# A change to a kernel

A Trainium2 kernel in raw Bass. Each change is traced through the code before it is run; then its result is given, and at the end why.

## The inputs

From the reference program:

~~~python
D_MODEL = 1024
BATCH = 1
SEQ = 256
DEPTH = 2
CTX_LEN = 256
GRID_W = 64
N_EVEN = (DEPTH + 1) // 2
N_ODD = DEPTH // 2
DEEPNORM_ALPHA = (2.0 * DEPTH) ** 0.25
DEEPNORM_BETA = (8.0 * DEPTH) ** -0.25
LN_EPS = 1e-5
RMS_EPS = 1e-6
N_MOD = 9
D_FF = 2816
MACARON_WEIGHT = 0.5
GDN_HEADS = 4
GDN_HEAD_DIM = 128
GDN_WIDTH = GDN_HEADS * GDN_HEAD_DIM
GDN_CONV = 5
GDN_CHUNK = 64
CONV_CH = D_MODEL // 2
CONV_WIDTH = 31
EVEN_SPLITS = (3 * GDN_WIDTH, 4 * GDN_WIDTH, 4 * GDN_WIDTH + 4 * GDN_HEADS)
EVEN_IN = 4 * GDN_WIDTH + 4 * GDN_HEADS + 2 * CONV_CH
EVEN_OUT = GDN_WIDTH + CONV_CH
ATT_HEADS = 8
ATT_KV_HEADS = 2
ATT_GROUP = ATT_HEADS // ATT_KV_HEADS
ATT_HEAD_DIM = 128
ATT_BLOCK = 128
ROPE_THETA = 10000.0
ODD_IN = (ATT_HEADS + 2 * ATT_KV_HEADS) * ATT_HEAD_DIM
ODD_OUT = ATT_HEADS * ATT_HEAD_DIM
HEAD_DIM = 64
A_HEADS = 8
B_HEADS = 8
M_HEADS = 4
M_HEAD_DIM = 128
BRANCH_WIDTH = 512
N_BRANCH = 3
MOBA_BLOCK = 256
MOBA_TOPK = 3
IDX_HEADS = 8
IDX_DIM = 64
def setup_inputs(seed=0):
    out = dict(first_inputs(seed))
    for name, value in second_inputs(seed + 1).items():
        if name != "x":
            out[name + "_2"] = value
    return out
def setup_inputs(seed=0):
    import zlib
    import numpy as np
    out = dict(_drawn_inputs(seed))
    spreads = {}
    factors = {'ctx': 4.92,
     'ada_b': 4.662,
     'gdn_a_log': 4.968,
     'gdn_dt_bias': 3.319,
     'gdn_out_norm': 8.0,
     'cf_dw_bias': 8.0,
     'cf_ln_g': 8.0,
     'cf_ln_b': 8.0,
     'attn_q_norm': 8.0,
     'attn_k_norm': 8.0,
     'norm_g_2': 4.277,
     'mem_norm_g_2': 8.0,
     'final_g_2': 2.722}
    for name, (base, spread) in spreads.items():
        noise = np.random.default_rng([zlib.crc32(name.encode()), seed]).standard_normal(out[name].shape)
        drawn = base * np.exp(spread * noise) if base else spread * noise
        out[name] = __import__('jax').numpy.asarray(drawn.astype(out[name].dtype))
    for name, factor in factors.items():
        out[name] = (out[name] * factor).astype(out[name].dtype)
    return out
~~~

## The kernel

This version passes the check below. Parts that the changes do not touch are left out, as marked.

~~~python
from contextlib import ExitStack
import numpy as np
import concourse.bass as bass
from concourse import mybir
F32 = mybir.dt.float32
F32R = mybir.dt.float32r
ALU = mybir.AluOpType
ACTF = mybir.ActivationFunctionType
AXX = mybir.AxisListType.X
MUL, ADD, SUB = ALU.mult, ALU.add, ALU.subtract
D, T, L = 1024, 512, 256
KD = D // 128
DFF = 2816
KF = DFF // 128
ALPHA = 4.0 ** 0.25
CH = 1024
NSLOT = 3
NFIRST = 16
NSPL = 4
HC = CH // 2
# ... lines 21 to 63 left out
def constant_list():
# ... lines 65 to 77 left out
        up = same & ((r // b) % 2 == 0) & ((c // b) % 2 == 1)
# ... lines 79 to 102 left out
    C, S, R = np.ones((128, L)), np.zeros((128, L)), np.zeros((128, 128))
# ... lines 104 to 139 left out
        self.at, self.total, self.sems = {}, {}, {}
    def sig(self, *key, by=None, also=None, n=1):
        name = by or SEMAPHORE.get(key[0], key[0])
        self.total[name] = self.total.get(name, 0) + n
        for k in (key, also):
            if k:
                self.at[k] = (name, self.total[name])
        return self.sems.get(name), n
    def done(self, *key):
        name, value = self.at[key] if self.sems else (None, 0)
        return self.sems.get(name), value
# ... lines 151 to 159 left out
    def wait_ge(self, sem, value):
        if sem is not None and self.seen.get(sem.name, 0) < value:
            self.seen[sem.name] = value
            self.eng.wait_ge(sem, value)
    def all(self, steps, done):
        for key in steps:
            self.wait_ge(*done(*key))
class Rot:
    def __init__(self, bufs):
        self.bufs, self.free, self.i = bufs, [[] for _ in bufs], -1
    def get(self):
        n = len(self.bufs)
        self.i = next(i % n for i in range(self.i + 1, self.i + 1 + n) if self.free[i % n] is not None)
        free, self.free[self.i] = self.free[self.i], None
        return self.bufs[self.i], free, self.i
    def give(self, i, *steps):
        self.free[i] = list(steps)
def halves(n):
    return [(0, 0, 256), (1, 256, 512)] if n == T else [(0, 0, n)]
def build(nc, nch, W, PRM, CST, XT, MT, OUT, stage="all"):
    ctx = ExitStack()
    with ctx:
# ... lines 182 to 185 left out
        X = sb("X", KD * T)
# ... lines 187 to 199 left out
        at = {}
# ... lines 201 to 205 left out
        def P(name, a=0, b=None):
            t, o, w = at[name]
            return t[:, o + a:o + (w if b is None else b)]
# ... lines 209 to 218 left out
        Xt = [X[:, k * T:(k + 1) * T] for k in range(KD)]
        MX = [X[:, k * T + 256:(k + 1) * T] for k in range(KD)]
        XM = [(R(k * T, T), R((KD + k) * T, T)) for k in range(KD)]
        wk = [work[:, 512 * i:512 * i + 512] for i in range(9)]
        accS, accQ, w_mean, w_rstd = wk[5:9]
        id64 = P("id64")
        QK = [B(16624 + i * 512, 512) for i in range(8)]
        V = [B(8192 + i * 512, 512) for i in range(4)]
# ... lines 227 to 238 left out
        S = [B(18672 + d * 512, 512) for d in range(2)]
# ... lines 240 to 246 left out
        def sm(n):
# ... lines 248 to 254 stand in the diff
        egl = colG.rearrange("p (d h c) -> p d h c", d=2, h=4)
        mods = [sm(144).rearrange("p (i m s) -> p i m s", i=9, s=2) for _ in range(2)]
# ... lines 257 to 259 left out
        sig, done = signals.sig, signals.done
        tiles, side, ends, kinds, split_halves, split_at = [], [], set(), [], [], {}
        CUT = ("cut",)
        def order():
            small_at[0] = small_top
            pos = {"h": -1, "s": 0, "off": HC, "raw": False, "unsplit": False, "pool": False, "auto": None, "a": 0, "n": 0}
# ... lines 266 to 271 stand in the diff
            gens, later = [], []
            def new():
                pos["n"] += 1
                return pos["n"]
# ... lines 276 to 299 left out
            def tile_of(name, idx, c0):
                return lambda k: [(name, idx, 128 * k, 128, c0, 128, 0)]
# ... lines 302 to 323 left out
            def linear(key, w, src, n):
                bank, free, bi = banks.get()
                for k, (hi, lo, need) in enumerate(src):
                    tile = yield from take(w(k))
                    yield "linear", key, bank, free, k, len(src), tile, (hi, lo), need, n
                    if k % 4 == 3 and pos["auto"]:
                        i, steps, of = pos["auto"]
                        pos["auto"] = i + 1, steps, of
                        if (i + 1) * steps // of > i * steps // of:
# ... lines 333 to 349 stand in the diff
                    tile = yield from take([(name, idx, 128 * k, 128, c0, w, 0)], w)
                    yield "by_token", key, [b[0][:, 0:w] for b in both], sum((b[1] for b in both), []), k, tile, xs, src[k]
# ... lines 352 to 357 left out
            def dual(raw, hi, lo, need, eng="pool"):
# ... lines 359 to 361 left out
            def spread(n, col, need):
                b, free, bi = banks.get()
# ... lines 364 to 374 stand in the diff
                nb = n // 128
                yield "root", u, col[:, 0:nb], b[:, 0:nb], scale, eps, [("colsum", u)] + cfree
                banks.give(bi, ("sd", u))
                yield "inverse", u, col[:, 8:8 + nb], col[:, 0:nb]
            def root_spread(n, c):
                u, b, bi, col, cfree, ci = c
# ... lines 381 to 383 left out
            class Sums:
# ... lines 385 to 407 left out
                def finish(self, count, eps):
                    n, nb = self.n, self.n // 128
                    if not self.both:
                        c = yield from columns(n, [(accQ, self.q), (accS, self.p)])
# ... lines 412 to 421 stand in the diff
                    yield "inverse", u, col[:, 8:8 + nb], col[:, 4:4 + nb]
# ... lines 423 to 496 left out
            def gate_cols(l, i, half):
                gt = sm(16).rearrange("p (m s) -> p m s", s=2)
                u = new()
                n = conditions(l, i)
# ... lines 501 to 511 stand in the diff
                u = new()
                xs, ms = [("xs", u, k) for k in range(KD)], []
                yield "ln_sub", u, 0, n, mean[0], [mean[1]] + sums.q
                for k in range(KD):
# ... lines 516 to 534 left out
                    sqs.give(mi, t)
                    ms.append([t])
# ... lines 537 to 544 stand in the diff
                l, j = f // 2, f % 2
                H = [(R(2 * KD * T + m * n, n), R(2 * KD * T + (KF + m) * n, n)) for m in range(KF)]
                hs = []
                if early:
                    slots = Rot([B(2 * KD * T + (KF + m) * T, T) for m in range(KF - 4, KF)])
# ... lines 550 to 567 stand in the diff
                    banks.give(iu, ("glu", f, m))
                    h = yield from dual(t[:, 0:n], H[m][0], H[m][1], [("glu", f, m)])
                    tmps.give(i, h)
# ... lines 571 to 576 stand in the diff
                        slots.give(i, ("up", f, KF - 1))
                    gens.append(ada_vec(late, slots))
                    pos["auto"] = 0, KD * len(late) + 2, 4 * KD + 4
                gate = yield from gate_cols(l, 2 + 6 * j, 0.5)
# ... lines 581 to 646 left out
            def even_mixer(xs, ms):
                f0 = [("down", 0, KD - 1), pos["colsum"]]
# ... lines 649 to 657 stand in the diff
                cgen, padded = conformer(), set()
# ... lines 659 to 661 left out
                def qkv(m, r=None):
# ... lines 663 to 675 stand in the diff
                        yield "conv_glu", m, g, bg, bv, free
                        banks.give(gi, ("glu_s", m))
                        banks.give(vi, ("glu_y", m))
                        tmps.give(i, ("glu_y", m))
                        padded.add(m)
                    return gate_half
                def z_of(m):
                    b, bi = yield from linear(("z", m), tile_of("even_w_in", (0,), 1536 + 128 * m), src, T)
                    yield "z_silu", m, b, f0
# ... lines 685 to 691 stand in the diff
                        normed.append(m)
# ... lines 693 to 703 stand in the diff
                banks.give(bi, ("ca",))
# ... lines 705 to 881 left out
                def out_tile(k):
                    return lambda i: tile_of("even_w_out", (0,), 128 * k)((i + 4) % 8)
                gate = yield from gate_cols(0, 5, 1.0)
                sums = Sums(T, need=fm)
# ... lines 886 to 892 stand in the diff
                nxt = yield from norm_cols("ln_g01", "ln_b01", 0, 6, 7)
                return (yield from layer_norm(T, sums, "ln_g01", "ln_b01", nxt, XM))
            def attend(items, PB, PT):
                def scores(it):
# ... lines 897 to 899 left out
                    st, sfree, si = stats.get()
# ... lines 901 to 961 left out
            def odd_mixer(xs, ms):
                yield from flush()
                f0 = [("down", 2, KD - 1), pos["colsum"]]
                Q = [B(8192 + h * 256, 256) for h in range(8)]
                K = [B(10240 + h * 512, 512) for h in range(2)]
                VK = [B(11264 + k * 256, 256) for k in range(4)]
                O = [(R(12288 + h * 256, 256), R(14336 + h * 256, 256)) for h in range(8)]
                PB = Rot([B(16384 + i * 512, 512) for i in range(3)])
                PT = Rot([B(17920 + i * 512, 512) for i in range(3)])
# ... lines 971 to 979 stand in the diff
                    u2 = f"head{m}"
                    def stats_():
                        c = yield from columns(n, [(sq, [("sq", u)])])
                        sqs.give(i, ("colsum", c[0]))
                        yield from root(n, c, 1.0 / 128, "eps6")
                        later.append(lambda: product(c))
                    def product(c):
                        b2, key, i2 = yield from root_spread(n, c)
                        r, rfree, ri = tmps.get()
                        raw, wfree, wi_ = raws.get()
                        yield "head_unit", u2, n, r[:, 0:n], b2[:, 0:n], [key] + rfree, raw[:, 0:n], b[:, 0:n], g, wfree + f0
                        banks.give(i2, ("hu_r", u2))
                        banks.give(bi, ("hu", u2))
                        tmps.give(ri, ("hu", u2))
                        rest = []
                        if n > L:
                            yield "head_rest", u2, dst[:, L:n], raw[:, L:n], f0
# ... lines 997 to 1004 stand in the diff
                xs4 = [(i * 128, i * 128 + 128) for i in range(4)]
# ... lines 1006 to 1011 left out
                def items():
                    for h in range(8):
                        for i in range(2):
                            def sink(o, t, h=h, i=i):
                                hi, lo = (x[:, i * 128:(i + 1) * 128] for x in O[h])
# ... lines 1017 to 1022 left out
                tO = {}
# ... lines 1024 to 1030 stand in the diff
                        yield from memory_keys(0, h - 3, srcm, f0)
                        yield from pump()
                    yield from headnorm(h, 256, "qn", Q[h])
                    yield from pump()
                yield from flush()
                yield from memory_values(0, srcm, f0, pump)
# ... lines 1037 to 1042 stand in the diff
                    yield from residual(("attn_out", k), b, bi, k, L, gate, sums, xs[k])
                nxt = yield from norm_cols("ln_g11", "ln_b11", 1, 6, 7)
                return (yield from layer_norm(L, sums, "ln_g11", "ln_b11", nxt, XM))
            def odd_values(xs4, src, VK, need):
                both = [banks.get() for _ in range(4)]
                for k in range(KD):
                    tile = yield from take([("attn_w_in", (0,), 128 * k, 128, 1280, 256, 0)], 256)
# ... lines 1050 to 1055 left out
            def second_block(xs, tsum):
# ... lines 1057 to 1069 left out
                for l in range(2):
# ... lines 1071 to 1207 left out
                    for m in range(KD):
                        acc, afree, ai = sqs.get()
# ... lines 1210 to 1216 left out
                        x = yield from dual(acc, *MG[m], [("merge", l, m, 2)] + fmg)
# ... lines 1218 to 1224 stand in the diff
                        banks.give(bi, ("x2", l, k))
# ... lines 1226 to 1230 left out
            ms = []
            G, Bc = (sm(16).rearrange("p (m s) -> p m s", s=2) for _ in range(2))
            pos["unsplit"] = "half"
            for e in range(2):
# ... lines 1235 to 1238 left out
                for k in range(4 * e, 4 * e + 4):
                    m, mfree, mi = sqs.get()
                    yield "first_mod", k, m, G, Bc, [("cols", f"first{e}")] + mfree
# ... lines 1242 to 1248 stand in the diff
            xs, ms = yield from even_mixer(xs, ms)
            for i in range(2):
                accs.free[i] = accs.free[i] + [("cfn", 3), ("wk", 3, 1)]
            xs, ms = yield from ffn(1, T, xs, ms, ("ln_g02", "ln_b02"), ("ln_g02", "ln_b02", 1, 0, 1), todo[12:19], todo[19:22], [("so", 7)])
            xs, ms = yield from ffn(2, T, xs, ms, ("ln_g10", "ln_b10"), ("ln_g10", "ln_b10", 1, 3, 4), todo[22:28], todo[28:32], [("down", 1, KD - 1)])
            xs, ms = yield from odd_mixer(xs, ms)
            xs, tsum = yield from ffn(3, L, xs, ms, ("ln_g12", "ln_b12"), None)
# ... lines 1256 to 1258 left out
        for _ in order():
# ... lines 1260 to 1324 left out
        def tensor_program(pe, w):
# ... lines 1326 to 1338 left out
            def linear(key, bank, free, k, nk, tile, x, need, n):
                if k == 0:
                    w.all(free, done)
                w.all(need, done)
                hi, lo = weights(tile)
                out = bank[:, 0:n]
                pe.matmul(out, hi, x[0], start=k == 0, stop=False)
                pe.matmul(out, hi, x[1], start=False, stop=False)
                finish(pe.matmul(out, lo, x[0], start=False, stop=k == nk - 1), tile, key if k == nk - 1 else None)
# ... lines 1348 to 1376 left out
            def ada_turn(l, gs, row, bank, free):
                w.wait_ge(*done("prm"))
                w.wait_ge(*done("ada_row", l, gs[-1]))
# ... lines 1380 to 1383 left out
            def ada_sum(l, g, acc, conds, bank, free):
# ... lines 1385 to 1387 left out
                for q in range(4):
# ... lines 1389 to 1402 stand in the diff
                for t in range(n // 128):
# ... lines 1404 to 1607 left out
        def scalar_program(act, w):
# ... lines 1609 to 1619 left out
            def dual(u, raw, hi, lo, need, eng):
                w.all(need, done)
                act.activation(hi, raw, ACTF.Copy).then_inc(*sig("dhi", u))
            def evacuate(key, out, b, need):
                w.all(need, done)
                act.activation(out, b, ACTF.Copy).then_inc(*sig("evac", *key))
            def ada_row(l, g, j, row, bank, rfree):
# ... lines 1627 to 1630 left out
                act.activation(row[rows, :], bank[rows, :], ACTF.Copy).then_inc(*sig("ada_row", l, g))
            def square(u, sq, ap, need):
                w.all(need, done)
                act.activation(sq, ap, ACTF.Square).then_inc(*sig("sq", u))
            def root(u, out, b, scale, eps, need):
                w.all(need, done)
                act.activation(out, b, ACTF.Sqrt, scale=scale, bias=P(eps)).then_inc(*sig("sd", u))
# ... lines 1638 to 1648 stand in the diff
                act.activation(t, bg, ACTF.Silu).then_inc(*sig("silu", f, m))
            def ln_mod(u, k, n, m, G, Bc, need):
                if n == T:
                    w.wait_ge(*done("ln_mul", u, k))
                    w.all(need, done)
                    act.activation(m[:, L:T], Xt[k][:, L:T], ACTF.Identity, scale=G[:, k, 1:2], bias=Bc[:, k, 1:2]).then_inc(*sig("ln_m1", u, k))
            def ln_out(u, k, n, g, b):
                if k % 2 == 0:
# ... lines 1657 to 1668 stand in the diff
                act.activation(R1[64:128, :], bab[64:128, :], ACTF.Sigmoid).then_inc(*sig("beta"))
            def gates_exp():
                w.wait_ge(*done("g_z"))
# ... lines 1672 to 1682 stand in the diff
            def conv_glu(m, g, bg, bv, free):
                w.wait_ge(*done("glu_g", m))
                w.all(free, done)
                act.activation(g, bg, ACTF.Sigmoid).then_inc(*sig("glu_s", m))
            def z_silu(m, b, f0):
# ... lines 1688 to 1690 left out
            def tail_columns(b, free):
# ... lines 1692 to 1699 left out
            def decay(h, d, b, taken):
                E = lane[h % 2][d][2]
# ... lines 1702 to 1755 left out
            def scores(u, it, b, free, p, pfree, st, sfree):
# ... lines 1757 to 1761 left out
                for i in range(nq):
                    ins = act.activation(p[:, i * nk:(i + 1) * nk], src[:, i * nk:(i + 1) * nk], ACTF.Exp,
                                         bias=st[:, 2 + i:3 + i], scale=it["scale"], accum_out=st[:, 4 + i:5 + i])
                ins.then_inc(*sig("exp", u))
            def probs_turn(u, it, b, free, p, pt, ptfree):
                w.wait_ge(*done("pt", u))
                w.all(ptfree, done)
                act.activation(pt, b, ACTF.Copy).then_inc(*sig("ptc", u))
            def gated(l, piece, m, dst, b, fn, need):
                w.wait_ge(*done("proj", l, piece, m))
                w.all(need, done)
                act.activation(dst, b, fn).then_inc(*sig("gated", l, piece, m))
            def index_head(l, h, q, k, b, need, rl, rfree, IDX):
                w.wait_ge(*done("idx_mm", l, h))
# ... lines 1776 to 1783 stand in the diff
                w.wait_ge(*done("prm"))
# ... lines 1785 to 1809 left out
                    dve.tensor_tensor(lo_half(h), raw_half(h), hi_half(h), SUB).then_inc(*sig("lo", h, by="lo_dve"))
# ... lines 1811 to 1833 left out
            def ada_mod(l, g, conds, bank):
                w.wait_ge(*done("ada_t", l, g))
                dve.tensor_tensor(md[l][:, 8 * g:8 * g + 8].rearrange("p (a s) -> p a s", s=2)[:, :, 0:conds],
                                  bank[:, 0:8].rearrange("p (a s) -> p a s", s=2)[:, :, 0:conds],
                                  P(f"ada_b{l}", 4 * g, 4 * g + 4).unsqueeze(2).broadcast_to([128, 4, conds]), ADD).then_inc(*sig("mod", l, g))
            def acc_dve(u, dst, src, copy, need):
# ... lines 1840 to 1853 stand in the diff
            def inverse(u, out, v):
# ... lines 1855 to 1868 left out
                dve.tensor_tensor(G, G, gg, MUL).then_inc(*sig("cols", u))
# ... lines 1870 to 1880 stand in the diff
                dve.tensor_tensor(t, t, bu, MUL).then_inc(*sig("glu", f, m))
            def first_mod(k, m, G, Bc, need):
# ... lines 1883 to 1886 left out
                ins.then_inc(*sig("first_mod", k))
# ... lines 1888 to 1896 left out
            def ln_mod(u, k, n, m, G, Bc, need):
# ... lines 1898 to 1903 stand in the diff
                    w.wait_ge(*done("ln_mul", u, k))
                    dve.tensor_scalar(x, x, P(g, k, k + 1), P(b, k, k + 1), MUL, ADD).then_inc(*sig("xs", u, k, by="xs_dve"))
            xr, mr, er, zr, z2, pr = (x[0:64, :] for x in gate_tmp[0:6])
            def gates_in(bab, f0):
                w.wait_ge(*done("ab"))
                w.all(f0, done)
                dve.tensor_scalar(xr, bab[0:64, :], P("dtb")[0:64], None, ADD).then_inc(*sig("gate_x"))
            def gates_exp():
# ... lines 1912 to 1937 left out
            def gates_scan():
# ... lines 1939 to 1945 left out
                dve.tensor_scalar(pr, pr, nega[0:64], -1.0, MUL, MUL).then_inc(*sig("g_log"))
# ... lines 1947 to 1951 left out
                dve.tensor_tensor_scan(R1[0:32, :], gate_tmp[6][0:32, :], pr[0:32, :], 0.0, MUL, ADD).then_inc(*sig("scan_f"))
            def gates_back():
                dve.tensor_tensor_scan(R1[32:64, ::-1], gate_tmp[6][32:64, :], pr[32:64, ::-1], 0.0, MUL, ADD).then_inc(*sig("scan_b"))
            def gates_rest():
                R1c, R2c = (x.rearrange("p (c i) -> p c i", i=64) for x in (R1, R2))
                w.wait_ge(*done("scan_f"))
# ... lines 1958 to 1964 stand in the diff
                link(dve.tensor_scalar(a3, cp[:, :, 0:256], P("conv", 5 * m, 5 * m + 1), None, MUL))
                for j in range(1, 5):
                    linked()
                    ins = dve.scalar_tensor_tensor(a3, cp[:, :, j:j + 256], P("conv", 5 * m + j, 5 * m + j + 1), a3, MUL, ADD)
                    if j < 4:
                        link(ins)
                ins.then_inc(*sig("conv", m))
            def qk_unit(m, r, key):
                w.wait_ge(*done(*key))
                w.wait_ge(*done("qkv", m))
                dve.tensor_tensor(QK[m], QK[m], r, MUL).then_inc(*sig("qk", m))
            def conv_glu(m, g, bg, bv, free):
                w.wait_ge(*done("glu_s", m))
                w.wait_ge(*done("glu_v", m))
# ... lines 1979 to 2018 left out
            def decayed(h, d, bG):
                E = lane[h % 2][d][2]
                w.wait_ge(*done("de", h, d))
                w.wait_ge(*done("gram", h))
                dve.tensor_tensor(AT[d][h], four(E), four(bG[:, 0:256]), MUL).then_inc(*sig("at", h, d))
# ... lines 2024 to 2033 left out
            def level_u(h, d, lv, b, free):
                TU = lane[h % 2][d][1]
# ... lines 2036 to 2119 left out
                dve.tensor_scalar(nb, mx, -it["scale"], None, MUL).then_inc(*sig("nmax", u))
# ... lines 2121 to 2139 left out
                dve.tensor_scalar(wi, b[:, 0:16], 8 ** -0.5, 0.125, MUL, MUL).then_inc(*sig("wi", l))
# ... lines 2141 to 2170 left out
            def merge(l, m, n, acc, t, b, mix, need):
# ... lines 2172 to 2179 left out
                dve.tensor_tensor(acc, acc, t, ADD).then_inc(*sig("merge", l, m, n))
            def add_x(l, k, b):
                x = Xt[k][:, 0:L]
                w.wait_ge(*done("w_out", l, k))
                dve.tensor_tensor(x, x, b, ADD).then_inc(*sig("x2", l, k))
            def final(k, r, key):
                x = Xt[k][:, 0:L]
                w.wait_ge(*done(*key))
# ... lines 2188 to 2194 stand in the diff
        def gpsimd_program(pool, w):
            def tables():
                w.wait_ge(*done("prm"))
                w.wait_ge(*done("cst"))
            def split(h, use):
                if use and split_at[h] % 2:
                    w.wait_ge(*done("hi", h))
                    pool.tensor_tensor(lo_half(h), raw_half(h), hi_half(h), SUB).then_inc(*sig("lo", h, by="lo_pool"))
            def dual(u, raw, hi, lo, need, eng):
                if eng == "pool":
                    w.wait_ge(*done("dhi", u))
                    pool.tensor_tensor(lo, raw, hi, SUB).then_inc(*sig("dlo", u, by="dlo_pool"))
# ... lines 2207 to 2216 left out
            def decay(h, d, b, taken):
                E = lane[h % 2][d][2]
# ... lines 2219 to 2296 left out
        for name, idx, r0, nr, c0, ncol, at in parts:
# ... lines 2298 to 2316 left out
~~~

## The check

Each version is built for the chip and then run in the instruction-level simulator with its race detector on. The run must end, and the outputs must be finite and agree with the reference within bounds. A version can fail by a data race, a semaphore race, a deadlock, NaN or inf, wrong values, a read of memory that it has not written, or a refusal by the build. The simulator fills memory that was never written with NaN and refuses most reads of bytes that still belong to an earlier tile. The race detector takes semaphore waits and drains, with what follows from them, as order. Queue order serves between TensorE's matmuls and transposes, except in the row-tile case below; on another engine it does not order a compute instruction's write after an earlier compute instruction's read, whatever the distance. It also counts as data races, when nothing orders them, two engines on one PSUM bank and 32-partition quadrant, reads included; two matmuls from different row tiles of one tiling mode into one bank and quadrant; and two Pool instructions in which different Q7 cores both read or both write the same 16 partitions, the cores being counted from each operand's start partition. A wait on an engine's compute instruction covers its earlier compute instructions. Most reads of SBUF or PSUM bytes last written under another tensor's name are refused, padding included.

## Change 1, to the kernel above

~~~diff
--- before.py
+++ after.py
@@ -248,7 +248,7 @@
             small_at[0] += n
             assert small_at[0] <= 980
             return small[:, small_at[0] - n:small_at[0]]
-        nega, colA, colT, colB, colG, wi, mx8, cs = (sm(n) for n in (1, 64, 32, 32, 64, 16, 16, 16))
+        nega, scratch, colA, colT, colB, colG, wi, mx8, cs = (sm(n) for n in (1, 1, 64, 32, 32, 64, 16, 16, 16))
         cA4 = colA.rearrange("p (t q h) -> p t q h", t=4, q=4)
         cT4 = colT.rearrange("p (t q h) -> p t q h", t=4, q=2)
         cB4 = colB.rearrange("p (t q h) -> p t q h", t=4, q=2)
@@ -266,6 +266,7 @@
             banks, tmps, sqs = Rot(PS), Rot(wk[0:3]), Rot(wk[3:5])
             cols_ = Rot([sm(16) for _ in range(4)])
             stats = Rot([sm(8) for _ in range(4)])
+            ga, ba = sm(8), sm(8)
             arows = Rot([arow[:, 0:512], arow[:, 512:1024]])
             accs = Rot([(wk[7], wk[8]), (arow[:, 0:512], arow[:, 512:1024])])
             accs.give(1, ("ada_t", 0, 0), ("ada_t", 0, 1))
@@ -333,17 +334,18 @@
                             yield from pump()
                 yield from run_later()
                 return bank, bi
-            def pair(key0, key1, w0, w1, src, n, between=None):
-                both = [banks.get() for _ in range(2)]
+            def side_by_side(keys, ws, src, n, between=None):
+                all_ = [banks.get() for _ in keys]
+                ns = n if isinstance(n, tuple) else (n,) * len(keys)
                 for k in range(len(src)):
                     if between:
                         yield from between(k)
                     hi, lo, need = src[k]
-                    for (bank, free, bi), key, w in zip(both, (key0, key1), (w0, w1)):
+                    for (bank, free, bi), key, w, n in zip(all_, keys, ws, ns):
                         tile = yield from take(w(k))
-                        yield "linear", key, bank, free, k, len(src), tile, (hi, lo), need, n
+                        yield "linear", key, bank, free, k, len(src), tile, (hi[:, 0:n], lo[:, 0:n]), need, n
                 yield from run_later()
-                return [(bank, bi) for bank, _, bi in both]
+                return [(bank, bi) for bank, _, bi in all_]
             def by_token(key, name, idx, c0, w, xs, src, out, need, between=None):
                 both = [banks.get() for _ in range(len(xs))]
                 for k in range(KD):
@@ -364,11 +366,11 @@
                 u = new()
                 yield "spread", u, b, col, n, need + free
                 return b, ("spread", u), bi
-            def columns(n, squares, plain=()):
+            def columns(n, squares):
                 b, free, bi = banks.get()
                 col, cfree, ci = cols_.get()
                 u = new()
-                yield "colsum", u, b, squares, plain, n, free
+                yield "colsum", u, b, squares, n, free
                 return u, b, bi, col, cfree, ci
             def root(n, c, scale, eps):
                 u, b, bi, col, cfree, ci = c
@@ -412,10 +414,14 @@
                         pos["colsum"] = ("colsum", c[0])
                         yield from root(n, c, 1.0 / count, eps)
                         return (yield from root_spread(n, c))
-                    c = yield from columns(n, [(accQ, self.q)], [(accS, self.s)])
+                    bs, sfree, si = banks.get()
+                    us = new()
+                    yield "colsum", us, bs, [(accS, self.s)], n, sfree
+                    c = yield from columns(n, [(accQ, self.q)])
                     u, b, bi, col, cfree, ci = c
                     pos["colsum"] = ("colsum", u)
-                    yield "moments", u, b, col, nb, count, cfree
+                    yield "moments", u, us, bs, b, col, nb, count, cfree
+                    banks.give(si, ("ln_mean", u))
                     banks.give(bi, ("ln_var", u))
                     yield "deviation", u, col[:, 4:4 + nb], eps, ("ln_pos", u)
                     mean = yield from spread(n, col[:, 0:nb], [("ln_mean", u)])
@@ -501,11 +507,9 @@
                 yield "gate_cols", u, gt[:, :, 0:n], mods[l][:, i, :, 0:n], half, mod_ready(l, i)
                 return gt, ("gatec", u)
             def residual(key, bank, bi, k, n, gate, sums, xneed):
-                t, free, i = tmps.get()
                 u = new()
-                yield "residual", u, k, n, t, bank, gate[0], [key, gate[1]] + free, xneed
-                banks.give(bi, ("res_t", u))
-                tmps.give(i, ("res_x", u))
+                yield "residual", u, k, n, bank, gate[0], [key, gate[1]], xneed
+                banks.give(bi, ("res_x", u))
                 yield from sums.add(Xt[k][:, 0:n], [("res_x", u)], k == KD - 1)
             def layer_norm(n, sums, g, b, nxt, out):
                 mean, r = yield from sums.finish(D, "eps5")
@@ -537,8 +541,9 @@
                 if nxt is None:
                     return [[x] for x in xs], following
                 def update():
+                    yield "alpha_cols", u, ga, ba, g, b
                     for k in range(KD):
-                        yield "ln_update", u, k, n, g, b
+                        yield "ln_update", u, k, n, ga, ba
                 later.append(update)
                 return [[x] for x in xs], ms
             def ffn(f, n, xs, ms, ln, nxt, early=(), late=(), free=()):
@@ -550,18 +555,22 @@
                     for i in range(4):
                         slots.give(i, *free)
                     gens.append(ada_vec(early, slots))
-                    pos["auto"] = 0, KD * len(early) + 2, 4 * (KF - 7)
+                    pos["auto"] = 0, KD * len(early) + 2, 4 * (KF - 8)
                 src = [(XM[k][0][:, 0:n], XM[k][1][:, 0:n], ms[k]) for k in range(KD)]
+                def gate_up(m):
+                    return [("gate", f, m), ("up", f, m)], [tile_of("ffn_w_gu", (l, j), at + 128 * m) for at in (0, DFF)]
+                (k0, w0), (k1, w1) = gate_up(0), gate_up(1)
+                first = yield from side_by_side(k0 + k1, w0 + w1, src, n)
                 for m in range(KF):
                     if m == KF - 4:
                         pos["auto"] = None
                         yield from drain()
-                    wg, wu = tile_of("ffn_w_gu", (l, j), 128 * m), tile_of("ffn_w_gu", (l, j), DFF + 128 * m)
-                    if m:
-                        bg, ig = yield from linear(("gate", f, m), wg, src, n)
-                        bu, iu = yield from linear(("up", f, m), wu, src, n)
+                    if m < 2:
+                        (bg, ig), (bu, iu) = first[2 * m:2 * m + 2]
                     else:
-                        (bg, ig), (bu, iu) = yield from pair(("gate", f, m), ("up", f, m), wg, wu, src, n)
+                        (kg, ku), (wg, wu) = gate_up(m)
+                        bg, ig = yield from linear(kg, wg, src, n)
+                        bu, iu = yield from linear(ku, wu, src, n)
                     t, free, i = tmps.get()
                     yield "glu", f, m, t[:, 0:n], bg[:, 0:n], bu[:, 0:n], free
                     banks.give(ig, ("silu", f, m))
@@ -571,6 +580,7 @@
                     hs.append(h)
                 if f == 0:
                     yield "tables",
+                yield "sqrt_table",
                 if late:
                     slots = Rot([B(i * T, T) for i in range(4)])
                     for i in range(4):
@@ -649,9 +659,10 @@
                 CP = Rot([two(B(26864 + i * 520, 520)) for i in range(2)])
                 yield "pads", CP.bufs, f0
                 src = [(XM[k][0], XM[k][1], ms[k]) for k in range(KD)]
-                (bab, iab), first = yield from pair(
-                    ("ab",), ("qkv_mm", 0), lambda k: [("even_w_in", (0,), 128 * k, 128, 2048 + 4 * r, 4, 32 * r) for r in range(4)],
-                    tile_of("even_w_in", (0,), 0), src, T)
+                (bab, iab), first, first_v, second = yield from side_by_side(
+                    [("ab",), ("qkv_mm", 0), ("glu_v", 0), ("qkv_mm", 4)],
+                    [lambda k: [("even_w_in", (0,), 128 * k, 128, 2048 + 4 * r, 4, 32 * r) for r in range(4)],
+                     tile_of("even_w_in", (0,), 0), tile_of("even_w_in", (0,), 2064), tile_of("even_w_in", (0,), 512)], src, T)
                 yield "gates_in", bab, f0
                 banks.give(iab, ("gate_x",), ("beta",))
                 chain_ = gate_chain()
@@ -663,13 +674,20 @@
                     b, bi = r or (yield from linear(("qkv_mm", m), tile_of("even_w_in", (0,), 128 * m), src, T))
                     cp, free, ci = CP.get()
                     ac, afree, ai = tmps.get()
-                    yield "short_conv", m, cp, ci, b, free, ac, afree, (QK + V)[m], f0
+                    yield "short_conv", m, cp, ci, b, free, ac, afree
                     banks.give(bi, ("conv_in", m))
                     CP.give(ci, ("conv", m))
-                    tmps.give(ai, ("qkv", m))
+                    yield from conv_silu()
+                    silu.append((m, ac, ai))
                     yield from advance(chain_)
-                def glu_of(m):
-                    bv, vi = yield from linear(("glu_v", m), tile_of("even_w_in", (0,), 2064 + 128 * m), src, T)
+                silu = []
+                def conv_silu():
+                    while silu:
+                        m, ac, ai = silu.pop()
+                        yield "conv_silu", m, ac, (QK + V)[m], f0
+                        tmps.give(ai, ("qkv", m))
+                def glu_of(m, r=None):
+                    bv, vi = r or (yield from linear(("glu_v", m), tile_of("even_w_in", (0,), 2064 + 128 * m), src, T))
                     def gate_half():
                         bg, gi = yield from linear(("glu_g", m), tile_of("even_w_in", (0,), 2576 + 128 * m), src, T)
                         g, free, i = tmps.get()
@@ -685,7 +703,7 @@
                     banks.give(bi, ("sz", m))
                 half, normed = None, []
                 for n, m in enumerate((0, 4, 1, 5, 2, 6, 3, 7, 8, 9, 10, 11)):
-                    yield from qkv(m, first if n == 0 else None)
+                    yield from qkv(m, (first, second)[n] if n < 2 else None)
                     if normed:
                         yield from l2norm(normed.pop(0))
                     if m < 8:
@@ -693,11 +711,12 @@
                     if n >= 8:
                         yield from z_of(n - 8)
                     elif n % 2 == 0:
-                        half = yield from glu_of(n // 2)
+                        half = yield from glu_of(n // 2, None if n else first_v)
                     else:
                         yield from half()
                     if len(padded) > 1:
                         yield from cstep(3)
+                yield from conv_silu()
                 yield from flush()
                 b, free, bi = banks.get()
                 yield "gate_columns", b, free
@@ -886,7 +905,7 @@
                 both = None
                 for k in range(KD):
                     if k == 0:
-                        both = yield from pair(("out", 0), ("out", 1), out_tile(0), out_tile(1), srcs, T, heads)
+                        both = yield from side_by_side([("out", 0), ("out", 1)], [out_tile(0), out_tile(1)], srcs, T, heads)
                         cols_.give(hi, ("hscale", 1))
                     b, bi = both[k] if k < 2 else (yield from linear(("out", k), out_tile(k), srcs, T))
                     yield from residual(("out", k), b, bi, k, T, gate, sums, xs[k])
@@ -971,9 +990,9 @@
                 raws = Rot([B(19456 + i * 512, 512) for i in range(3)])
                 MN = [(R(23808 + i * 256, 256), R(25856 + i * 256, 256)) for i in range(8)]
                 yield "load_memory", xs[KD - 1]
-                def headnorm(m, n, g, dst):
-                    b, bi = yield from linear(("attn_in", m), tile_of("attn_w_in", (0,), 128 * m),
-                                              [(XM[k][0][:, 0:n], XM[k][1][:, 0:n], ms[k]) for k in range(KD)], n)
+                def headnorm(m, n, g, dst, r=None):
+                    b, bi = r or (yield from linear(("attn_in", m), tile_of("attn_w_in", (0,), 128 * m),
+                                                    [(XM[k][0][:, 0:n], XM[k][1][:, 0:n], ms[k]) for k in range(KD)], n))
                     sq, free, i = sqs.get()
                     u = new()
                     yield "square", u, sq[:, 0:n], b[:, 0:n], [("attn_in", m)] + free
@@ -997,8 +1016,10 @@
                             rest = [("hrest", u2)]
                         rope(raw, [("hu", u2)], ("rotT", "ropeC", "ropeS"), dst, f0, lambda t: raws.give(wi_, t, *rest), u2)
                     later.append(stats_)
+                first, first_q = yield from side_by_side([("attn_in", 8), ("attn_in", 0)], [tile_of("attn_w_in", (0,), 128 * m) for m in (8, 0)],
+                                                         [(XM[k][0], XM[k][1], ms[k]) for k in range(KD)], (T, L))
                 for h in range(2):
-                    yield from headnorm(8 + h, T, "kn", K[h])
+                    yield from headnorm(8 + h, T, "kn", K[h], None if h else first)
                 sums = Sums(L, both=False, need=f0)
                 for k in range(KD):
                     yield from sums.add(MX[k], [("m",)], k == KD - 1)
@@ -1024,7 +1045,7 @@
                 gens.append(attend(items(), PB, PT))
                 srcm = []
                 for h, ks in ((0, (0, 1)), (1, (2, 3, 4)), (2, (5, 6, 7))):
-                    yield from headnorm(h, 256, "qn", Q[h])
+                    yield from headnorm(h, 256, "qn", Q[h], None if h else first_q)
                     srcm.extend((yield from scaled_memory(0, MN, f0, ks)))
                 for h in range(3, 8):
                     if h < 7:
@@ -1037,6 +1058,7 @@
                 yield from drain()
                 gate = yield from gate_cols(1, 5, 1.0)
                 sums = Sums(L, need=[pos["colsum"]])
+                yield "sqrt_table",
                 srcs = [(*O[h], [tO[h, 0], tO[h, 1]]) for h in range(8)]
                 for k in range(KD):
                     b, bi = yield from linear(("attn_out", k), tile_of("attn_w_out", (0,), 128 * k), srcs, L)
@@ -1218,7 +1240,7 @@
                         sqs.give(ai, x)
                         t_mg.append(x)
                     tsum = Sums(L, both=False, need=[pos["colsum"]])
-                    nxs = []
+                    yield "sqrt_table",
                     for k in range(KD):
                         b, bi = yield from linear(("w_out", l, k), tile_of("w_out_2", (l,), 128 * k), [(*MG[m], [t_mg[m]]) for m in range(KD)], L)
                         yield "add_x", l, k, b[:, 0:L]
@@ -1242,7 +1264,11 @@
                     t = yield from dual(m, *XM[k], [("first_mod", k)])
                     sqs.give(mi, t)
                     ms.append([t])
-            xs = [[("x", k // 4)] for k in range(KD)]
+            xs = [[("x_scaled", k)] for k in range(KD)]
+            def first_scale():
+                for k in range(KD):
+                    yield "first_scale", k
+            later.append(first_scale)
             pos["unsplit"] = False
             todo = [(0, g, 2) for g in range(4, 18)] + [(1, g, 2 if g < 10 else 1) for g in range(18)]
             xs, ms = yield from ffn(0, T, xs, ms, ("ln_g00", "ln_b00"), ("ln_g00", "ln_b00", 0, 3, 4), todo[0:8], todo[8:12], [("ada", 0, 3)])
@@ -1389,14 +1415,13 @@
                     for s in range(conds):
                         ins = pe.matmul(bank[:, 2 * q + s:2 * q + s + 1], acc[s][:, 128 * q:128 * q + 128], P("ones")[:, 0:1], start=True, stop=True)
                 ins.then_inc(*sig("ada_t", l, g))
-            def colsum(u, b, squares, plain, n, free):
+            def colsum(u, b, squares, n, free):
                 w.wait_ge(*done("cst"))
                 w.all(free, done)
-                for at_, lst in ((4, plain), (0, squares)):
-                    for t in range(n // 128 if lst else 0):
-                        for i, (ap, need) in enumerate(lst):
-                            w.all(need, done)
-                            ins = pe.matmul(b[:, at_ + t:at_ + t + 1], ap[:, 128 * t:128 * t + 128], P("ones")[:, 0:1], start=i == 0, stop=i == len(lst) - 1)
+                for t in range(n // 128):
+                    for i, (ap, need) in enumerate(squares):
+                        w.all(need, done)
+                        ins = pe.matmul(b[:, t:t + 1], ap[:, 128 * t:128 * t + 128], P("ones")[:, 0:1], start=i == 0, stop=i == len(squares) - 1)
                 ins.then_inc(*sig("colsum", u))
             def spread(u, b, col, n, need):
                 w.all(need, done)
@@ -1638,11 +1663,11 @@
             def deviation(u, v, eps, key):
                 w.wait_ge(*done(*key))
                 act.activation(v, v, ACTF.Sqrt, bias=P(eps)).then_inc(*sig("sd", u))
-            def residual(u, k, n, t, bank, gt, need, xneed):
-                w.all(need, done)
-                for s, a, b in halves(n):
-                    ins = act.activation(t[:, a:b], bank[:, a:b], ACTF.Copy, scale=gt[:, k, s:s + 1])
-                ins.then_inc(*sig("res_t", u))
+            def sqrt_table():
+                act.activation(scratch, P("eps5"), ACTF.Sqrt)
+            def first_scale(k):
+                w.wait_ge(*done("first_mod", k))
+                act.activation(Xt[k], Xt[k], ACTF.Copy, scale=ALPHA).then_inc(*sig("x_scaled", k))
             def glu(f, m, t, bg, bu, free):
                 w.wait_ge(*done("gate", f, m))
                 w.all(free, done)
@@ -1657,12 +1682,13 @@
                     w.wait_ge(*done("ln_mul", u, k))
                     x = Xt[k][:, 0:n]
                     act.activation(x, x, ACTF.Identity, scale=P(g, k, k + 1), bias=P(b, k, k + 1)).then_inc(*sig("xs", u, k, by="xs_act"))
-            def ln_update(u, k, n, g, b):
+            def ln_update(u, k, n, ga, ba):
+                w.wait_ge(*done("alpha", u))
                 w.wait_ge(*done("ln_m0", u, k))
                 if n == T:
                     w.wait_ge(*done("ln_m1", u, k))
                 x = Xt[k][:, 0:n]
-                act.activation(x, x, ACTF.Identity, scale=P(g, k, k + 1), bias=P(b, k, k + 1)).then_inc(*sig("xs", u, k, by="xs_act"))
+                act.activation(x, x, ACTF.Identity, scale=ga[:, k:k + 1], bias=ba[:, k:k + 1]).then_inc(*sig("xs", u, k, by="xs_act"))
             def gates_in(bab, f0):
                 w.wait_ge(*done("ab"))
                 w.all(f0, done)
@@ -1672,11 +1698,12 @@
                 act.activation(gate_tmp[2][0:64, :], gate_tmp[3][0:64, :], ACTF.Exp).then_inc(*sig("g_e"))
             def gates_ratio():
                 act.activation(nega[0:64], P("alog")[0:64], ACTF.Exp).then_inc(*sig("g_a"))
-            def short_conv(m, cp, ci, b, free, ac, afree, dst, f0):
+            def short_conv(m, cp, ci, b, free, ac, afree):
                 w.wait_ge(*done("qkv_mm", m))
                 w.wait_ge(*done("pad", ci))
                 w.all(free, done)
                 act.activation(cp[:, :, 2:258], two(b), ACTF.Copy).then_inc(*sig("conv_in", m))
+            def conv_silu(m, ac, dst, f0):
                 w.wait_ge(*done("conv", m))
                 w.all(f0, done)
                 act.activation(dst, ac, ACTF.Silu).then_inc(*sig("qkv", m))
@@ -1776,8 +1803,8 @@
                 w.all(rfree, done)
                 act.activation(rl, b, ACTF.Relu).then_inc(*sig("relu", l, h))
             run({f.__name__: f for f in (
-                tables, start, split, dual, evacuate, ada_row, square, root, deviation, residual, glu, ln_mod, ln_out, ln_update,
-                gates_in, gates_exp, gates_ratio, short_conv, conv_glu, z_silu, tail_columns, turn_kv, decay, unit_turn, q_decay,
+                tables, start, split, dual, evacuate, ada_row, square, root, deviation, sqrt_table, first_scale, glu, ln_mod, ln_out, ln_update,
+                gates_in, gates_exp, gates_ratio, short_conv, conv_silu, conv_glu, z_silu, tail_columns, turn_kv, decay, unit_turn, q_decay,
                 u_values, w_keys, tail_keys, scan_out, head_squares, conformer_silu, head_root, head_unit, scores, probs_turn, gated, index_head)})
         def vector_program(dve, w):
             def tables():
@@ -1840,14 +1867,15 @@
                 w.all(need, done)
                 ins = dve.tensor_copy(dst, src) if copy else dve.tensor_tensor(dst, dst, src, ADD)
                 ins.then_inc(*sig("acc", u, by="acc_dve"))
-            def moments(u, b, col, nb, count, cfree):
+            def moments(u, us, bs, b, col, nb, count, cfree):
                 m, v = col[:, 0:nb], col[:, 4:4 + nb]
-                w.wait_ge(*done("colsum", u))
+                w.wait_ge(*done("colsum", us))
                 w.all(cfree, done)
-                dve.tensor_scalar(m, b[:, 4:4 + nb], 1.0 / count, None, MUL).then_inc(*sig("ln_mean", u))
+                dve.tensor_scalar(m, bs[:, 0:nb], 1.0 / count, None, MUL).then_inc(*sig("ln_mean", u))
                 w.wait_ge(*done("ln_mean", u))
                 link(dve.tensor_tensor(v, m, m, MUL))
                 linked()
+                w.wait_ge(*done("colsum", u))
                 dve.scalar_tensor_tensor(v, b[:, 0:nb], 1.0 / count, v, MUL, SUB).then_inc(*sig("ln_var", u))
                 w.wait_ge(*done("ln_var", u))
                 dve.tensor_scalar(v, v, 0.0, None, ALU.max).then_inc(*sig("ln_pos", u))
@@ -1870,11 +1898,13 @@
             def gate_cols(u, gt, mod, half, need):
                 w.all(need, done)
                 dve.tensor_scalar(gt, mod, half, None, MUL).then_inc(*sig("gatec", u))
-            def residual(u, k, n, t, bank, gt, need, xneed):
-                x = Xt[k][:, 0:n]
-                w.wait_ge(*done("res_t", u))
+            def residual(u, k, n, bank, gt, need, xneed):
+                w.all(need, done)
                 w.all(xneed, done)
-                dve.scalar_tensor_tensor(x, x, ALPHA, t[:, 0:n], MUL, ADD).then_inc(*sig("res_x", u))
+                for s, a, b in halves(n):
+                    x = Xt[k][:, a:b]
+                    ins = dve.scalar_tensor_tensor(x, bank[:, a:b], gt[:, k, s:s + 1], x, MUL, ADD)
+                ins.then_inc(*sig("res_x", u))
             def glu(f, m, t, bg, bu, free):
                 w.wait_ge(*done("silu", f, m))
                 w.wait_ge(*done("up", f, m))
@@ -1898,6 +1928,9 @@
                 w.wait_ge(*done("ln_mul", u, k))
                 w.all(need, done)
                 dve.tensor_scalar(m[:, 0:L], Xt[k][:, 0:L], G[:, k, 0:1], Bc[:, k, 0:1], MUL, ADD).then_inc(*sig("ln_m0", u, k))
+            def alpha_cols(u, ga, ba, g, b):
+                dve.tensor_scalar(ga, P(g), ALPHA, None, MUL)
+                dve.tensor_scalar(ba, P(b), ALPHA, None, MUL).then_inc(*sig("alpha", u))
             def ln_out(u, k, n, g, b):
                 if k % 2:
                     x = Xt[k][:, 0:n]
@@ -1958,7 +1991,7 @@
                 dve.tensor_tensor(R2c[0:32], R1c[0:32, :, 63:64].broadcast_to([32, 8, 64]), R1c[0:32], SUB)
                 w.wait_ge(*done("scan_b"))
                 dve.tensor_tensor(R2c[32:64], R1c[32:64, :, 0:1].broadcast_to([32, 8, 64]), R1c[32:64], SUB).then_inc(*sig("r2", also=("gates_done",)))
-            def short_conv(m, cp, ci, b, free, ac, afree, dst, f0):
+            def short_conv(m, cp, ci, b, free, ac, afree):
                 a3 = two(ac)
                 w.wait_ge(*done("conv_in", m))
                 w.all(afree, done)
@@ -2188,7 +2221,7 @@
                 dve.scalar_tensor_tensor(x, x, P("fin_g", k, k + 1), r, MUL, MUL).then_inc(*sig("final", k))
             run({f.__name__: f for f in (
                 tables, start, split, dual, ada_turn, ada_vec, ada_mod, acc_dve, moments, inverse, norm_cols, gate_cols, residual, glu, first_mod, ln_sub, ln_mul,
-                ln_mod, ln_out, gates_in, gates_exp, gates_ratio, gates_series0, gates_series1, gates_series2, gates_scan, gates_back,
+                ln_mod, alpha_cols, ln_out, gates_in, gates_exp, gates_ratio, gates_series0, gates_series1, gates_series2, gates_scan, gates_back,
                 gates_rest, short_conv, qk_unit, conv_glu, conformer, conformer_moments, gate_columns, tail_columns, decay, decayed, unit,
                 level_p, level_u, scale_u, scan_v, scan_s, scan_out, scan_own, head_root, head_scale, head_out, mem_unit, mem_scale, head_unit, scores,
                 rope, rms_scale, index_weights, index_head, top8, select, gate_out, merge, add_x, final)})
~~~

### Trace

1. Hunks, in order.
- `scratch`: one new column of `small`; the later column buffers move by one.
- `ga, ba`: two 8-column buffers.
- `pair` becomes `side_by_side`: any number of banks, with a width per key.
- `columns`/`colsum` lose `plain`; `finish` takes a second bank `bs`.
- `residual` drops its `tmps` buffer and its ScalarE half.
- `update` yields `alpha_cols` first.
- `ffn` runs m = 0 and 1 over four banks; `pos["auto"]` is rescaled; `sqrt_table` is added.
- `even_mixer`: four banks side by side, `conv_silu` split off and delayed.
- `odd_mixer`: `first_q` computed early.
- `second_block`: `nxs` removed. Start: `first_scale`, semaphore `x_scaled`.
- Engine programs follow these, with `alpha` new and `res_t` gone.

2. Columns. `small_at` grows by 1 + 8 + 8 = 17 under `assert small_at[0] <= 980`. Several `sm` calls lie in lines left out, so the total cannot be formed. The shift of one fp32 column keeps 4-byte alignment.

3. `side_by_side`. With n = T and four keys, `ns` is (512,)*4, made before the inner loop rebinds `n`. Trip k = 0 takes four tiles and issues three matmuls per bank; the wait on `free` stands under `k == 0`, once per bank. Trip k = 7 passes the key to `finish`, since `k == nk - 1`. For `(T, L)`, key ("attn_in", 8) gets 512 columns and ("attn_in", 0) gets `hi[:, 0:256]`, which is what `headnorm(0, 256, ...)` built for itself. Each bank holds its own group, so no `first_mm` of one group clears another's bits; the Trainium skill's PSUM page makes the bank and quadrant the unit of clearing.

4. Can the bank rotation run dry? `Rot.get` fails if every `free` is None. In `ffn` four banks are held at the start, and m = 0 and m = 1 each return two through `("silu", f, m)` and the glu. In `even_mixer`, `iab` returns after `gates_in`, first returns at `conv_in`, `first_v` and second within the first two trips. In `odd_mixer`, `first_q` is held across both K heads and `odd_values`, which takes four. Two head banks plus four plus one is seven, and a spread bank makes eight. Whether a flush comes in between, and how many banks `PS` has, is left out. A risk is noted, not shown.

5. `pos["auto"]`. A `linear` of eight k fires at k = 3 and 7, so four per m. Formerly m = 1..17 gave 68 ticks against 60; now m = 2..17 gives 64 against 56. The margin of eight is kept, and `drain()` at m = 18 finishes the rest.

6. `moments`. TensorE sums accS into `bs` under `us`, then accQ into `b` under `u`. VectorE waits `done("colsum", us)`, reads `bs[:, 0:nb]` and signals `ln_mean`; it waits `done("colsum", u)` before reading `b`. The bank `bs` returns on `("ln_mean", u)`, its only reader. Could VectorE read `bs` while TensorE writes `b`? Those are different banks. Does `pos["colsum"] = ("colsum", u)` still protect accS? The `us` matmuls precede `u` on TensorE and a wait on `u` covers them. Old columns 4.. now lie at 0.. of another bank, and the reads were moved to match. The values are unchanged.

7. `residual`. VectorE computes bank*gate + x from `dve.scalar_tensor_tensor(x, bank[:, a:b], gt[:, k, s:s + 1], x, MUL, ADD)`: one PSUM tensor input, one SBUF tensor, a pointer scalar. The skill's PSUM page allows one tensor input from PSUM, so the operands are legal. It waits `need` (matmul key and `gatec`) and `xneed`. The two halves are disjoint and the increment is on the second. The bank returns on `res_x`, after its only reader. `res_t` was named in `residual` alone and left with it.

8. Is x multiplied by ALPHA exactly once before each residual? For ffn 0, `first_scale` does it and `xs` is `("x_scaled", k)`. For the even mixer and ffn 1, 2, the odd mixer and ffn 3, the x comes from `ln_update`, where `ga*x + ba` equals ALPHA*(g*x + b). The last `layer_norm` has `nxt is None`, so `ln_out` writes unscaled x, which the second block needs. The modulated inputs come from `ln_mod` before the update. `MX` is overwritten by `load_memory`, so scaling there does no harm.

9. `first_scale` in place. It waits `("first_mod", k)`, whose increment is on the last VectorE read of that x. It reaches `later` before ffn 0 and runs at the end of the first `side_by_side`, ahead of every residual of ffn 0. `done("x_scaled", k)` therefore names an earlier step, and only ScalarE increments that semaphore.

10. `ga` and `ba` are shared by five layer norms. Can VectorE overwrite them while ScalarE still reads? The eight `ln_update` reads signal `xs`, and the eight residuals of the next stage wait `xs[k]`, k = 7 included, on VectorE before that stage's `alpha_cols`. ScalarE's wait on `alpha`, carried by the `ba` write, covers the earlier `ga` write. Writes of two rounds are ordered by the same chain. Each norm's `update` waits for `ln_m0` and `ln_m1` before changing x, as printed.

11. `sqrt_table` writes `scratch`, which nobody reads, without an increment. Two such writes on ScalarE need order: between them VectorE waits on later ScalarE results (such as `silu`, `sq`), which cover the earlier write, and ScalarE then waits on VectorE (such as `ln_m0`, `glu`-fed steps, or `rms` in the second block). That chain orders them. `P("eps5")` is the bias operand already used by `deviation`.

12. `conv_silu`. Trip n = 0: qkv(0) finds an empty list and queues (0, ac). n = 1: qkv(4) emits the conv for 4, then the silu of 0, then `l2norm(0)`; so `("qkv", 0)` is issued before its reader. n = 11 queues m = 11, and the call before `flush()` empties it. The buffer returns only after the silu through `("qkv", m)`. At most two of three `tmps` are held by this path: pending plus new. Whether `cstep` holds others is left out. `dst` still waits `f0`. Waits point only to earlier steps, so no cycle arises.

13. Arguments. `first_v` has column 2064 (m = 0), second 512 = 128*4 for n = 1, m = 4. `short_conv` loses `dst, f0` in the yield and in both programs. `conv_silu`, `first_scale`, `sqrt_table` join the ScalarE list and `alpha_cols` the VectorE list. Whether `nxs` is used in the lines left out after `add_x` is not visible.

14. Weighing. No printed line gives a race, a cycle or a wrong factor. The remaining risks are exhaustion of banks, `tmps` or `small` columns at build time, in hidden lines. The riskiest new access is the reuse of `ga`/`ba`, closed by `w.all(xneed, done)` in VectorE's `residual`. The forecast is a pass.

Verdict before the run: it passes the check (chance of passing: 83 in 100).

### Result

The version passed the check. It also gave the right result on a Trainium2 chip.

## Why change 1 passed

A near version failed with a data race:

~~~text
PsumBankConflict: PSUM bank conflict (core 0): DVE READ(ps6) and the earlier PE WRITE(ps6) both use PSUM bank 6, partitions 0-31, and nothing orders them: the earlier instruction is PE instruction #1744 and engine DVE is only synchronized with PE instructions through #1740.
Prior Instruction I-4134 :  PE Matmult out=[dt.float32@ps6_set+3:[[512, 128], [1, 1]]] in=[dt.float32@cst_set+128:[[3203, 128], [1, 1]], dt.float32@work_set+3456:[[4608, 128], [1, 128]]] start_tensor_calc=True stop_tensor_calc=True tile_size=(128, 128) tile_position=(0, 0)  update:S[colsum]++1
[cut]
~~~

From that version to this one (the hunks that bear on the fault; one other is left out):

~~~diff
--- before.py
+++ after.py
@@ -415,8 +415,12 @@
                         yield from root(n, c, 1.0 / count, eps)
                         return (yield from root_spread(n, c))
-                    c = yield from columns(n, [(accQ, self.q)], [(accS, self.s)])
+                    bs, sfree, si = banks.get()
+                    us = new()
+                    yield "colsum", us, bs, [(accS, self.s)], n, sfree
+                    c = yield from columns(n, [(accQ, self.q)])
                     u, b, bi, col, cfree, ci = c
                     pos["colsum"] = ("colsum", u)
-                    yield "moments", u, b, col, nb, count, cfree
+                    yield "moments", u, us, bs, b, col, nb, count, cfree
+                    banks.give(si, ("ln_mean", u))
                     banks.give(bi, ("ln_var", u))
                     yield "deviation", u, col[:, 4:4 + nb], eps, ("ln_pos", u)
@@ -1412,14 +1416,11 @@
                         ins = pe.matmul(bank[:, 2 * q + s:2 * q + s + 1], acc[s][:, 128 * q:128 * q + 128], P("ones")[:, 0:1], start=True, stop=True)
                 ins.then_inc(*sig("ada_t", l, g))
-            def colsum(u, b, squares, plain, n, free):
+            def colsum(u, b, squares, n, free):
                 w.wait_ge(*done("cst"))
                 w.all(free, done)
-                for at_, lst in ((4, plain), (0, squares)):
-                    for t in range(n // 128 if lst else 0):
-                        for i, (ap, need) in enumerate(lst):
-                            w.all(need, done)
-                            ins = pe.matmul(b[:, at_ + t:at_ + t + 1], ap[:, 128 * t:128 * t + 128], P("ones")[:, 0:1], start=i == 0, stop=i == len(lst) - 1)
-                    if at_ and lst:
-                        ins.then_inc(*sig("colsum_s", u, by="colsum"))
+                for t in range(n // 128):
+                    for i, (ap, need) in enumerate(squares):
+                        w.all(need, done)
+                        ins = pe.matmul(b[:, t:t + 1], ap[:, 128 * t:128 * t + 128], P("ones")[:, 0:1], start=i == 0, stop=i == len(squares) - 1)
                 ins.then_inc(*sig("colsum", u))
             def spread(u, b, col, n, need):
@@ -1867,9 +1868,9 @@
                 ins = dve.tensor_copy(dst, src) if copy else dve.tensor_tensor(dst, dst, src, ADD)
                 ins.then_inc(*sig("acc", u, by="acc_dve"))
-            def moments(u, b, col, nb, count, cfree):
+            def moments(u, us, bs, b, col, nb, count, cfree):
                 m, v = col[:, 0:nb], col[:, 4:4 + nb]
-                w.wait_ge(*done("colsum_s", u))
+                w.wait_ge(*done("colsum", us))
                 w.all(cfree, done)
-                dve.tensor_scalar(m, b[:, 4:4 + nb], 1.0 / count, None, MUL).then_inc(*sig("ln_mean", u))
+                dve.tensor_scalar(m, bs[:, 0:nb], 1.0 / count, None, MUL).then_inc(*sig("ln_mean", u))
                 w.wait_ge(*done("ln_mean", u))
                 link(dve.tensor_tensor(v, m, m, MUL))
~~~

The riskiest change is `finish`. It lets VectorE take the mean of the accS sums while TensorE is still summing accQ.

The near version did this inside one bank. `colsum` wrote accS into columns 4 to 7 and signalled `colsum_s`, then wrote accQ into columns 0 to 3 of the same bank. Before its first read of that bank, `moments` waited for that bank's matmuls only on `done("colsum_s", u)`. The message's write goes to `ps6_set+3` and reads `work_set+3456`, which is accQ (`wk[6]`, from 3072) at t = 3, so it is the last accQ matmul. DVE was synchronized through #1740 and the write is #1744, so the four accQ matmuls were unordered. The reader is likely the `tensor_scalar` on `b[:, 4:4 + nb]`, the only read with no wait on the final `colsum` before it; the part of the message shown prints no DVE instruction.

Disjoint columns do not help. The rule, from the Trainium skill's PSUM page and the check, is per bank and 32-partition quadrant.

Here `bs, sfree, si = banks.get()` takes another bank, and `banks.give(si, ...)` comes only after `columns` has taken `b`, so the two differ. `w.wait_ge(*done("colsum", u))` now stands before the first read of `b`. The kernel before the change used one bank but waited for the final `colsum` before either read.

The trace in hindsight. The forecast was right. Step 6 decided it: separate banks for `us` and `u`, and a wait on each before its read.

Step 10 has one false claim: "Each norm's update waits for ln_m0 and ln_m1". `ln_update` waits for `ln_m1` only `if n == T`; of the five updates, the odd mixer's has n = L and waits for `ln_m0` alone. The result is unaffected, as `ln_m1` is issued only for n = T.

The counts in step 5 (68 against 60, 64 against 56) hold. Step 4 (banks), step 12 (`cstep`'s buffers) and step 13 (`nxs`) left doubts on lines left out, as did the column total in step 2. The pass settles those build doubts. Step 14 ranked `ga`/`ba` as riskiest; no run shows that access failing.

To carry over. When a wait is moved earlier so that VectorE reads part of a PSUM result sooner, check that TensorE no longer writes that bank in the same quadrants. Disjoint columns are not enough; a second bank, or a wait on the last matmul, is.
